# Moving the high-half weight rounding for the pointwise-conv and output-projection slabs from GpSimd to ScalarE

A Trainium2 kernel in raw Bass, reviewed for correctness before it was run.

## The reference

~~~python
import math
import jax, jax.numpy as jnp
from jax import lax
import numpy as np
D_MODEL = 1024
BATCH = 1
SEQ = 512
DEPTH = 2
N_META = 16
C_CONV = D_MODEL
CONV_K = 31
HEAD_DIM = 64
N_HEADS = D_MODEL // (2 * HEAD_DIM)
V_DIM = 2 * HEAD_DIM
Q_W = N_HEADS * 2 * HEAD_DIM
K_W = N_HEADS * 2 * HEAD_DIM
V_W = N_HEADS * V_DIM
GATE_W = 2 * D_MODEL
N_IN = 2 * C_CONV + Q_W + K_W + V_W + GATE_W
SPLITS = (2 * C_CONV, 2 * C_CONV + Q_W, 2 * C_CONV + Q_W + K_W, 2 * C_CONV + Q_W + K_W + V_W)
D_FF = 4 * D_MODEL
ROPE_THETA = 10000.0
BLOCK_Q = 128
NORM_EPS = 1e-6
SUBLN_EPS = 1e-5
kernel_name = 'hybrid_conformer_conv_diff_attn_gated'
def rms_norm(t, g, eps=NORM_EPS):
    t32 = t.astype(jnp.float32)
    y = t32 * lax.rsqrt(jnp.mean(t32 * t32, axis=-1, keepdims=True) + eps)
    return (y * g.astype(jnp.float32)).astype(t.dtype)
def layer_norm(t, g, b, eps=NORM_EPS):
    t32 = t.astype(jnp.float32)
    mu = jnp.mean(t32, axis=-1, keepdims=True)
    var = jnp.mean(jnp.square(t32 - mu), axis=-1, keepdims=True)
    y = (t32 - mu) * lax.rsqrt(var + eps)
    return (y * g.astype(jnp.float32) + b.astype(jnp.float32)).astype(t.dtype)
def rope_tables(n_pos, dim):
    inv = 1.0 / (ROPE_THETA ** (jnp.arange(0, dim, 2, dtype=jnp.float32) / dim))
    ang = jnp.arange(n_pos, dtype=jnp.float32)[:, None] * inv[None, :]
    return jnp.cos(ang), jnp.sin(ang)
def apply_rope(t, cos, sin):
    c = cos[None, :, None, None, :]
    s = sin[None, :, None, None, :]
    t32 = t.astype(jnp.float32)
    t1, t2 = jnp.split(t32, 2, axis=-1)
    return jnp.concatenate([t1 * c - t2 * s, t2 * c + t1 * s], axis=-1).astype(t.dtype)
def causal_depthwise_conv(a, w, b):
    y = lax.conv_general_dilated(a, w.reshape(CONV_K, 1, C_CONV).astype(a.dtype), window_strides=(1,),
                                 padding=[(CONV_K - 1, 0)], dimension_numbers=('NWC', 'WIO', 'NWC'),
                                 feature_group_count=C_CONV)
    return y + b
def diff_attention(q, k, v, lam):
    L = q.shape[1]
    scale = HEAD_DIM ** -0.5
    outs = []
    for i in range(L // BLOCK_Q):
        kend = (i + 1) * BLOCK_Q
        qs = q[:, i * BLOCK_Q:kend]
        ks = k[:, :kend]
        vs = v[:, :kend]
        s = jnp.einsum('bqhcd,bkhcd->bchqk', qs, ks).astype(jnp.float32) * scale
        q_pos = i * BLOCK_Q + jnp.arange(BLOCK_Q)
        k_pos = jnp.arange(kend)
        mask = k_pos[None, :] <= q_pos[:, None]
        s = jnp.where(mask, s, -jnp.inf)
        p = jax.nn.softmax(s, axis=-1)
        a = p[:, 0] - lam * p[:, 1]
        outs.append(jnp.einsum('bhqk,bkhe->bqhe', a.astype(vs.dtype), vs))
    return jnp.concatenate(outs, axis=1)
def setup_inputs(seed: int = 0) -> dict:
    key = jax.random.key(seed)
    ks = jax.random.split(key, 20)
    f32 = jnp.float32
    nrm = lambda k, shape, s: jax.random.normal(k, shape, f32) * s
    return {
        'x': nrm(ks[0], (BATCH, SEQ, D_MODEL), 1.0),
        'meta_tokens': nrm(ks[1], (N_META, D_MODEL), 1.0),
        'norm_mix': 1.0 + nrm(ks[2], (DEPTH, D_MODEL), 0.02),
        'w_in': nrm(ks[3], (DEPTH, D_MODEL, N_IN), D_MODEL ** -0.5),
        'b_glu': nrm(ks[4], (DEPTH, 2 * C_CONV), 0.02),
        'conv_w': nrm(ks[5], (DEPTH, CONV_K, C_CONV), CONV_K ** -0.5),
        'conv_b': nrm(ks[6], (DEPTH, C_CONV), 0.02),
        'conv_ln_g': 1.0 + nrm(ks[7], (DEPTH, C_CONV), 0.02),
        'conv_ln_b': nrm(ks[8], (DEPTH, C_CONV), 0.02),
        'w_pw': nrm(ks[9], (DEPTH, C_CONV, D_MODEL), C_CONV ** -0.5),
        'b_pw': nrm(ks[10], (DEPTH, D_MODEL), 0.02),
        'q_norm': 1.0 + nrm(ks[11], (DEPTH, HEAD_DIM), 0.02),
        'k_norm': 1.0 + nrm(ks[12], (DEPTH, HEAD_DIM), 0.02),
        'lambdas': nrm(ks[13], (DEPTH, 4, HEAD_DIM), 0.1),
        'subln': 1.0 + nrm(ks[14], (DEPTH, V_DIM), 0.02),
        'w_o': nrm(ks[15], (DEPTH, D_MODEL, D_MODEL), D_MODEL ** -0.5),
        'norm_mlp': 1.0 + nrm(ks[16], (DEPTH, D_MODEL), 0.02),
        'w_up': nrm(ks[17], (DEPTH, D_MODEL, D_FF), D_MODEL ** -0.5),
        'w_down': nrm(ks[18], (DEPTH, D_FF, D_MODEL), 0.5 * D_FF ** -0.5),
    }
def reference(x, meta_tokens, norm_mix, w_in, b_glu, conv_w, conv_b, conv_ln_g, conv_ln_b, w_pw, b_pw,
              q_norm, k_norm, lambdas, subln, w_o, norm_mlp, w_up, w_down):
    B, S, D = x.shape
    L = S + N_META
    Lp = -(-L // BLOCK_Q) * BLOCK_Q
    meta = jnp.broadcast_to(meta_tokens[None].astype(x.dtype), (B, N_META, D))
    h = jnp.concatenate([meta, x, jnp.zeros((B, Lp - L, D), x.dtype)], axis=1)
    cos, sin = rope_tables(Lp, HEAD_DIM)
    for l in range(DEPTH):
        lam_init = 0.8 - 0.6 * math.exp(-0.3 * l)
        u = rms_norm(h, norm_mix[l])
        proj = u @ w_in[l]
        glu_in, q, k, v, gates = jnp.split(proj, SPLITS, axis=-1)
        a = glu_in + b_glu[l]
        a = a[..., :C_CONV] * jax.nn.sigmoid(a[..., C_CONV:])
        a = causal_depthwise_conv(a, conv_w[l], conv_b[l])
        a = jax.nn.silu(layer_norm(a, conv_ln_g[l], conv_ln_b[l]))
        y_conv = a @ w_pw[l] + b_pw[l]
        q = apply_rope(rms_norm(q.reshape(B, Lp, N_HEADS, 2, HEAD_DIM), q_norm[l]), cos, sin)
        k = apply_rope(rms_norm(k.reshape(B, Lp, N_HEADS, 2, HEAD_DIM), k_norm[l]), cos, sin)
        v = v.reshape(B, Lp, N_HEADS, V_DIM)
        lp = lambdas[l].astype(jnp.float32)
        lam = jnp.exp(jnp.sum(lp[0] * lp[1])) - jnp.exp(jnp.sum(lp[2] * lp[3])) + lam_init
        o = diff_attention(q, k, v, lam)
        o = rms_norm(o, subln[l], SUBLN_EPS) * (1.0 - lam_init)
        y_attn = o.reshape(B, Lp, D)
        g_conv, g_attn = jnp.split(gates, 2, axis=-1)
        merged = jax.nn.sigmoid(g_conv) * y_conv + jax.nn.sigmoid(g_attn) * y_attn
        h = h + merged @ w_o[l]
        u = rms_norm(h, norm_mlp[l])
        h = h + jnp.square(jax.nn.relu(u @ w_up[l])) @ w_down[l]
    return h[:, N_META:N_META + S]
_drawn_inputs = setup_inputs
def setup_inputs(seed=0):
    import zlib
    import numpy as np
    out = dict(_drawn_inputs(seed))
    spreads = {}
    factors = {'norm_mix': 2.897,
     'b_glu': 5.955,
     'conv_b': 3.32,
     'conv_ln_g': 5.775,
     'conv_ln_b': 6.531,
     'b_pw': 3.861,
     'q_norm': 5.998,
     'k_norm': 7.381,
     'subln': 5.524,
     'norm_mlp': 3.897}
    for name, (base, spread) in spreads.items():
        noise = np.random.default_rng([zlib.crc32(name.encode()), seed]).standard_normal(out[name].shape)
        drawn = base * np.exp(spread * noise) if base else spread * noise
        out[name] = __import__('jax').numpy.asarray(drawn.astype(out[name].dtype))
    for name, factor in factors.items():
        out[name] = (out[name] * factor).astype(out[name].dtype)
    return out
~~~

## The kernel before

This version passed the check below.

Parts that the change does not touch are left out, as marked.

~~~python
import math
from contextlib import ExitStack
import numpy as np
import concourse.bass as bass
from concourse import mybir
ACT = mybir.ActivationFunctionType
ALU = mybir.AluOpType
AX_X = mybir.AxisListType.X
F32 = mybir.dt.float32
F32R = mybir.dt.float32r
BF16 = mybir.dt.bfloat16
I32 = mybir.dt.int32
ds = bass.ds
P = 128
LAYERS = 2
D = 1024
NT = D // P
SEQ = 512
META = 16
T = META + SEQ
TAPS = 31
PAD = TAPS - 1
HEADS = 8
HD = 64
NORM_EPS = 1e-6
SUBLN_EPS = 1e-5
SCALE = HD ** -0.5
MASKED = -1e30
ROPE_THETA = 10000.0
TOK = [(0, META)] + [(META + P * i, P) for i in range(SEQ // P)]
NTOK = len(TOK)
SLAB = NT * 2 * P
N_GLU, N_QKV, N_GATE, N_PW, N_O, N_MLP = 8, 12, 8, 4, 4, 32
S_QKV = N_GLU
S_GATE = S_QKV + N_QKV
S_PW = S_GATE + N_GATE
S_O = S_PW + N_PW
S_MLP = S_O + N_O
SLABS = S_MLP + N_MLP
MLP_ORDER = [("up", 0), ("up", 1), ("down", 0), ("up", 2), ("down", 1), ("up", 3), ("down", 2), ("down", 3)]
A_GLU, A_GATE, A_PW, A_O, A_MLP = 0, 16, 32, 40, 48
A_TILES = A_MLP + 64
V_NMIX, V_NMLP, V_BA, V_BG, V_CB, V_LNG, V_LNB, V_BPW, V_SUB, V_CW = 0, 8, 16, 24, 32, 40, 48, 56, 64, 65
V_N = V_CW + NT * TAPS
R_COS, R_SIN, R_QN, R_KN, R_LAM = 0, NTOK * HD, 2 * NTOK * HD, 2 * NTOK * HD + HD, 2 * NTOK * HD + 2 * HD
R_N = R_LAM + 4 * HD
WIDTH = [META + P * i for i in range(NTOK)]
E_OFF = [1344, 1200, 928, 528, 0]
E_N = 1360
S_AT = {4: 0, 3: 0, 2: 0, 1: 272, 0: 432, "tail": 416}
FRONT = 512
GROUPS = [[2, 1, 0, "tail"], [4], [3]]
EARLY = 11
EARLY_TILES = 6
LATE = [(ch + j, k) for ch in range(0, NT, 2) for k in range(EARLY if ch < EARLY_TILES else 0, TAPS) for j in range(2)]
HEAD_TAPS = range(PAD - META + 1, TAPS)
ROUNDS = [[(1, 1), (2, 1), (3, 1), (4, 1)], [(2, 2), (3, 2), (4, 2), (4, 4)], [(3, 3), (4, 3), (0, 0)],
          [(1, 0), (2, 0), (3, 0), (4, 0)]]
BLOCK = {ij: n for n, ij in enumerate(sum(ROUNDS, []))}
KEYS = [1, 2, 3, 4, 0]
class Count:
    def __init__(self, eng, sem):
        self.eng, self.sem, self.n, self.off = eng, sem, 0, None
    def value(self, back=0):
        return self.n - back if self.off is None else self.off + (self.n - back)
    def mark(self, ins):
        ins.then_inc(self.sem, 1)
        self.n += 1
    def link(self, ins, back=0):
        self.mark(ins)
        if self.off is not None or self.n > back:
            self.eng.wait_ge(self.sem, self.value(back))
    def enter(self, i, per, first=0):
# ... lines 74 to 80 left out
def turns(eng, n, body, chain=None, per=0, peel=False):
    if peel:
        body(0)
    first = int(peel)
    with eng.Fori(first, n) as i:
        if chain:
            chain.enter(i, per, first)
# ... lines 88 to 101 left out
EARLY_GATES = 8
WARM = 22
MATRIX_ORDER = [{"first": "T q T T T k0 T< s00 k1 e00 T> T s01 T< e01 T> T s02 T< e02 T> T T< t00 s10 t01 e10 T> T s11 e11 pv0 T< s12 e12 T> y0 T T< t10 T> t11",
# ... lines 105 to 109 left out
VECTOR_ORDER = [{"zero": "35 rq 1",
# ... lines 111 to 117 left out
def schedule(layer, stage):
# ... lines 119 to 121 left out
    steps, tiles = [], iter(range(len(b_tiles(layer))))
    gates = iter([(k, part) for k in range(EARLY_GATES) for part in range(4)])
    for name in MATRIX_ORDER[layer]["first" if stage == 1 else "last" if stage == 4 else "mid"].split():
        what, arg = name.rstrip("012-<>"), name.lstrip("GTpvqksety")
# ... lines 126 to 161 left out
ROUND = transpose_rounds()
def build(nc, x_t, w_slabs, pvecs, rows_in, ident_in, mask_in, identb_in, out, h_spill, r_rows):
    ctx = ExitStack()
    with ctx:
        sem = lambda name: ctx.enter_context(nc.semaphore(name))
# ... lines 167 to 173 left out
        ROW = T * 4
# ... lines 175 to 247 left out
        psum = ctx.enter_context(nc.psum_tensor("psum", [P, 8, 512], F32))
        S_BANK, T_BANK, CONV_BANK = 2, 4, (6, 7)
        ST_BANK = (6, 7)
        SUM_BANK, SUM_COL = 6, 304
# ... lines 252 to 292 left out
        def rown(ap, i, layer, full=False):
            lo, n, k = (0, T, 2) if full else span(layer)
            return ap[:, ds(i, 1), lo:lo + n].rearrange("p o (a b) -> p (o a) b", a=k)
        def a_wait(eng, layer, slab, tile, k, col):
            if col == 0:
                eng.wait_ge(a_full, k + ((layer * A_TILES + tile) // 2 + 1))
            else:
                eng.wait_ge(w_used, k + (layer * SLABS + slab + 1))
        def a_read(layer, tile, k):
            return k + ((layer * A_TILES + tile) // 2 + 1)
# ... lines 303 to 325 left out
        def conv_tap(layer, first, ch, k, begins, ends):
            w = pvec[:, ds(first * TAPS + (V_CW + ch * TAPS + k), 1)]
            x = xg[:, ds(first + ch, 1), META + k:k + T]
            done = conv[:, ds(first + ch, 1), META:T]
            bank = CONV_BANK[ch % 2]
            acc = psum[:, bank:bank + 1, 0:SEQ]
            if k == 0:
                return nc.vector.tensor_scalar(acc, x, w, pvec[:, ds(first + (V_CB + ch), 1)], ALU.mult, ALU.add)
            return nc.vector.scalar_tensor_tensor(out=done if ends else acc, in0=x, scalar=w, in1=done if begins else acc, op0=ALU.mult, op1=ALU.add)
        def late_taps(chain, layer):
            for ch, k in LATE:
# ... lines 337 to 339 left out
        def _(sp):
            n = LAYERS * SLABS // 2
            slabs = w_slabs.rearrange("(i b) p c -> b i p c", b=2)
            for k, landed in enumerate(h_landed):
# ... lines 344 to 349 left out
            sp.dma_start(w_raw[:, 1, :], slabs[1, 0]).then_inc(w_landed[1], 16)
            with sp.Fori(1, n) as i:
                for b in range(2):
                    sp.wait_ge(w_ready, 2 * i + (b - 1))
                    sp.dma_start(w_raw[:, b, :], slabs[b, ds(i, 1)].rearrange("o p c -> p (o c)")).then_inc(w_landed[b], 16)
            for i in range(NT):
                sp.wait_ge(h_new, (LAYERS - 1) * NT + i + 1)
# ... lines 357 to 359 left out
        def _(pool):
            chain = Count(pool, p_chain)
            def split(b, nth, first=False):
                pool.wait_ge(w_landed[b], 16 * nth + 16)
                if not first:
                    pool.wait_ge(w_used, 2 * nth + (b - 1))
                nc.gpsimd.tensor_tensor(tick[:], ones[:, 0:1], ones[:, 0:1], ALU.mult)
                chain.link(nc.gpsimd.tensor_scalar(w_hi[:, b, :], w_raw[:, b, :], 1.0, 1.0, ALU.mult, ALU.mult))
                for c in range(0, SLAB, P):
                    last = nc.gpsimd.tensor_tensor(w_lo[:, b, c:c + P], w_raw[:, b, c:c + P], w_hi[:, b, c:c + P], ALU.subtract)
                last.then_inc(w_ready, 1)
            def split_low(b, nth, done):
                pool.wait_ge(w_high, done)
                for c in range(0, SLAB, P):
                    last = nc.gpsimd.tensor_tensor(w_lo[:, b, c:c + P], w_raw[:, b, c:c + P], w_hi[:, b, c:c + P], ALU.subtract)
                last.then_inc(w_ready, 1)
            def splits(first, last):
                with pool.Fori(0, last - first) as i:
                    chain.enter(i, 2)
                    for b in range(2):
# ... lines 380 to 401 left out
                    yield
            def turn(layer, pair, x):
                b_read_wait(pool, b_before(layer, pair) + b_of(layer, "qk"[x]))
                nth = (layer * 4 + pair) * 2 + x
                if nth:
                    pool.wait_ge(roped, nth)
                x4 = raw[:, x].rearrange("p t (g d) -> p t g d", d=HD)
                t4 = rtmp[:].rearrange("p t (g d) -> p t g d", d=HD)
                H2 = HD // 2
                nc.gpsimd.tensor_tensor(t4[:, :, :, 0:H2], x4[:, :, :, H2:HD], mid4(tabs[:, x, 1, :, 0:H2], 4), ALU.mult)
                nc.gpsimd.tensor_tensor(t4[:, :, :, H2:HD], x4[:, :, :, 0:H2], mid4(tabs[:, x, 1, :, H2:HD], 4), ALU.mult).then_inc(turned, 1)
            pool.wait_ge(const_ready, 1)
            pool.wait_ge(w_ready, 2)
            done = 1
            for layer in range(LAYERS):
                s0 = layer * SLABS + S_QKV
                splits(done, s0 // 2)
                split(0, s0 // 2)
                split(1, s0 // 2)
                taps = head_taps(layer)
                for s in range(s0 + 2, s0 + N_QKV + 2):
                    pair, x = (s - 2 - s0) // 3, (s - 2 - s0) % 3 - 1
                    if x == 0:
                        if pair:
                            pool.wait_ge(p_ready, layer * HEADS + 2 * pair - 1)
                        turn(layer, pair, 0)
                    elif x == 1:
                        pool.wait_ge(scaled, layer * 4 + pair + 1)
                        turn(layer, pair, 1)
                        if pair < 3:
                            pool.wait_ge(roped, (layer * 4 + pair) * 2 + 2)
                    elif pair in range(1, 4):
                        pool.wait_ge(max_ready, (layer * HEADS + 2 * pair - 2) * 3 + 1)
                    split_low(s % 2, s // 2, layer * N_QKV + s - 1 - s0)
                    if x < 0:
                        for _ in range(4):
                            next(taps, None)
                for _ in taps:
                    pass
                done = (s0 + N_QKV + 2) // 2
            splits(done, LAYERS * SLABS // 2)
        @block.tensor
        def _(pe):
            def a_tile(layer, slot, b, col, src, full=False, waits=None, blocks=range(NT)):
                lo, n, k = (0, T, 2) if full else span(layer)
                n //= k
                for kc in blocks:
                    if waits:
                        pe.wait_ge(waits[0], waits[1] + kc + 1)
                    cut = slice(kc * 2 * P + col * P, kc * 2 * P + col * P + P)
                    for m, (w, part) in enumerate([(w_hi, 0), (w_hi, 1), (w_lo, 0)]):
                        for j in range(k):
                            at0 = lo + j * n
                            last = nc.tensor.matmul(psum[:, 2 * slot + j, 0:n], w[:, b, cut], src[:, part, kc, at0:at0 + n],
                                                    start=(kc == 0 and m == 0), stop=(kc == NT - 1 and m == 2))
                return last
            def warm_up():
                for _ in range(WARM):
                    nc.tensor.matmul(psum[:, SUM_BANK + 1, 0:P], ones[:], ones[:], start=True, stop=True)
            def first_slab():
                for kc in range(NT):
                    if kc == 0:
                        pe.wait_ge(w_part, 1)
                    if kc == NT // 2:
                        pe.wait_ge(w_ready, 1)
                    pe.wait_ge(u_ready, kc + 1)
                    for col in range(2):
                        cut = slice(kc * 2 * P + col * P, kc * 2 * P + col * P + P)
                        for m, (w, part) in enumerate([(w_hi, 0), (w_hi, 1), (w_lo, 0)]):
                            for j in range(2):
                                last = nc.tensor.matmul(psum[:, 2 * col + j, 0:T // 2], w[:, 0, cut], u[:, part, kc, j * T // 2:(j + 1) * T // 2],
                                                        start=(kc == 0 and m == 0), stop=(kc == NT - 1 and m == 2))
                        if kc == NT - 1:
                            last.then_inc(w_used if col else a_full, 1)
            def a_slabs(layer, slab, tile, n_turns, src, ready, full=False, hooks=(), middle=None, begin=None):
                s0, n0 = layer * SLABS + slab, layer * A_TILES + tile
                def body(i, hooks=()):
                    hooks = list(hooks)
                    for b in range(1 if begin and isinstance(i, int) else 0, 2):
                        pe.wait_ge(w_ready, i * 2 + (s0 + b + 1))
                        for col in range(2):
                            third = full and isinstance(i, int) and b == 1 and col == 0
# ... lines 484 to 489 left out
                            else:
                                last = a_tile(layer, 2 if third else col, b, col, src, full, ready if not (b or col) else None)
                            last.then_inc(w_used if col else a_full, 1)
                            if hooks:
                                hooks.pop(0)()
# ... lines 495 to 498 left out
                if n_turns > 1:
                    with pe.Fori(int(bool(hooks or middle or begin)), n_turns) as i:
                        body(i)
            def partition_sums(layer, ready, value, src, full=False, cols=False):
# ... lines 503 to 510 left out
                last.then_inc(st_full, 1)
            def channel_sums(layer, ready, value, srcs, done, begins=True, ends=True):
                lo, n, k = span(layer)
                n //= k
                if ready:
                    pe.wait_ge(ready, value)
                for x, src in enumerate(srcs):
                    for j in range(k):
                        last = nc.tensor.matmul(psum[:, ST_BANK[j], 0:n], ones[:], src[:, lo + j * n:lo + j * n + n],
                                                start=begins and x == 0, stop=ends and x == len(srcs) - 1)
                last.then_inc(done, 1)
            def b_tile(layer, n, b, t, half):
                t0, tn = TOK[t]
# ... lines 524 to 529 left out
                if half != 0:
                    last.then_inc(w_used if t == NTOK - 1 else b_full, 1)
            def t_round(name):
                n = ROUND[name]
# ... lines 534 to 620 left out
            def early_gate(layer, k, part):
                slab, n = layer * SLABS + S_GATE + k // 2, layer * A_TILES + A_GATE + k
                if part == 0:
                    if k % 2 == 0:
# ... lines 625 to 630 left out
                if part == 3:
                    last.then_inc(w_used if k % 2 else a_full, 1)
            pe.wait_ge(const_ready, 1)
            warm_up()
            for layer in range(LAYERS):
# ... lines 636 to 646 left out
                for stage in range(5):
                    tiles, n = b_tiles(layer), b_before(layer, stage)
                    for step, x, *c in schedule(layer, stage):
                        if step == "tile":
                            what, t = tiles[x]
                            slab = layer * SLABS + S_QKV + 3 * stage + "vqk".index(what)
                            pe.wait_ge(w_ready, slab + 1)
                            b_tile(layer, n + x, slab % 2, t, c[0])
# ... lines 655 to 668 left out
                pe.wait_ge(exp_done, (layer + 1) * HEADS * 2 * 3)
                pe.wait_ge(a_free[1], (layer * A_TILES + A_GATE + EARLY_GATES) // 2)
                channel_sums(layer, ln_ready, layer + 1, [r_inv2[:], conv[:, NT - 1, :]], st_full)
                def squares_summed():
# ... lines 673 to 677 left out
                a_slabs(layer, S_GATE + 6, A_GATE + 12, 1, u, None)
                a_slabs(layer, S_PW, A_PW, 2, cact, (cact_ready, layer * NT))
                a_slabs(layer, S_O, A_O, 2, u, (m_ready, layer * NT))
                for k, (what, g) in enumerate(MLP_ORDER):
                    if what == "up":
                        a_slabs(layer, S_MLP + 4 * k, A_MLP + 8 * k, 2, u2, (u_ready, (layer * 2 + 1) * NT))
                        if g == 0:
                            partition_sums(layer, n_summed, layer + 1, sumsq)
                    else:
                        a_slabs(layer, S_MLP + 4 * k, A_MLP + 8 * k, 2, hid[g % 2], (hid_ready, (layer * 4 + g) * NT))
        @block.scalar
        def _(act):
# ... lines 690 to 693 left out
                nc.scalar.mul(dst[:, 0, i, lo:lo + n], h[:, i, lo:lo + n], pvec[:, gain + i:gain + i + 1]).then_inc(u_hi, 1)
                act.wait_ge(u_ready, k)
                nc.scalar.activation(sq[:, par, lo:lo + n], h[:, i, lo:lo + n], ACT.Square).then_inc(n_sq, 1)
            def b_evict(layer, pair, j, what, t):
                n = b_before(layer, pair) + j
                tn = TOK[t][1]
                s = layer * SLABS + S_QKV + 3 * pair + "vqk".index(what)
                if t == NTOK - 1:
                    act.wait_ge(w_used, s + 1)
                else:
                    act.wait_ge(b_full, n + 1 - (layer * N_QKV + 3 * pair + "vqk".index(what)))
                if what == "v":
                    if t == 0 and (layer or pair > 1):
                        before = ("pv", layer, 2 * pair - 3) if pair > 1 else ("pv", layer - 1, HEADS - 1)
                        act.wait_ge(t_full, ROUND[before] + 1)
                        if pair > 1 and 0 in q_tiles(layer):
                            act.wait_ge(t_full, ROUND["o0", layer, 2 * pair - 3] + 1)
                    nc.scalar.mul(v_sb[0:tn, pair % 2, t, :], psum[0:tn, n % 2, 0:2 * P], rs_t[0:tn, t:t + 1]).then_inc(b_free[n % 2], 1)
                else:
                    x = "qk".index(what)
                    if pair == 0:
                        act.wait_ge(raw_clear, layer + 1)
                    if pair:
                        act.wait_ge(t_full, ROUND["k", layer, pair - 1, x] + 1)
                    nc.scalar.copy(raw[0:tn, x, t, :], psum[0:tn, n % 2, 0:2 * P])
                    act.wait_ge(b_free[(n - 1) % 2], (n - 1) // 2 + 1)
                    for g in range(4):
                        last = nc.scalar.activation(squares[0:tn, g, :], psum[0:tn, n % 2, g * HD:(g + 1) * HD], ACT.Square, accum_out=ssq[0:tn, x, 4 * t + g:4 * t + g + 1])
                    last.then_inc(b_free[n % 2], 1)
                if t == NTOK - 1:
                    w_high_part(layer, s + 2)
            def w_high_part(layer, s):
                b = s % 2
                act.wait_ge(w_landed[b], 16 * (s // 2) + 16)
                nc.scalar.copy(w_hi[:, b, :], w_raw[:, b, :]).then_inc(w_high, 1)
            def exps(layer, hh, n):
                step = (layer * HEADS + hh) * 3 + n
                act.wait_ge(max_ready, step + 1)
                if n == 0 and hh:
                    act.wait_ge(t_full, ROUND["p", layer, hh - 1, 3] + 1)
                banks = s_banks(step)
                for c in range(2):
                    x = hh % 2 * 2 + c
                    if n == 1:
                        nc.scalar.activation(e[:, c, E_OFF[4] + FRONT:E_OFF[4] + T], s_tail[:, c, :], ACT.Exp,
                                             bias=nb[:, c, 4:5], scale=q_scale[:, 4, x:x + 1], accum_out=es[:, c, 5:6])
                    for i in GROUPS[n]:
                        if i in q_tiles(layer):
                            tn, w = TOK[i][1], min(WIDTH[i], FRONT)
                            ins = nc.scalar.activation(e[0:tn, c, E_OFF[i]:E_OFF[i] + w], psum[0:tn, banks[c], S_AT[i]:S_AT[i] + w], ACT.Exp,
                                                       bias=nb[0:tn, c, i:i + 1], scale=q_scale[0:tn, i, x:x + 1], accum_out=es[0:tn, c, i:i + 1])
                    ins.then_inc(exp_done, 1)
            def at_evict(layer, hh, half):
                g = layer * HEADS + hh
                if g:
                    act.wait_ge(t_full, ROUND[last_pv(layer, hh)] + 1)
                    if 0 in q_tiles(layer) and hh:
                        act.wait_ge(t_full, ROUND["o0", layer, hh - 1] + 1)
                for r in (2 * half, 2 * half + 1):
                    n = ROUND["p", layer, hh, r]
                    act.wait_ge(t_full, n + 1)
                    k, kn = (2 if r == 2 else 4), (META if r == 3 else P)
                    b0 = BLOCK[ROUNDS[r][0]]
                    last = nc.scalar.copy(a_t[0:kn, b0:b0 + k, :], psum[0:kn, T_BANK + n % 2, 0:k * P].rearrange("p (a b) -> p a b", a=k))
                    if r == 2 and 0 in q_tiles(layer):
                        last = nc.scalar.copy(a_t[0:META, BLOCK[0, 0], 0:META], psum[0:META, T_BANK + n % 2, 2 * P:2 * P + META])
                    last.then_inc(t_free[n % 2], 1)
            def o_evict(layer, hh):
# ... lines 762 to 773 left out
            def row_evict(layer):
                for name, t0, tn in [("r", META, SEQ), ("r0", 0, META)]:
                    if t0 or 0 in q_tiles(layer):
                        n = ROUND[name, layer]
                        act.wait_ge(t_full, n + 1)
                        announce(act, nc.scalar.copy(o_sq[0:HEADS, t0:t0 + tn], psum[0:HEADS, T_BANK + n % 2, 0:tn]), t_free[n % 2], n // 2 + 1)
                lo, n, k = span(layer)
                act.dma_start(r_rows[:, lo:lo + n], o_sq[0:HEADS, lo:lo + n]).then_inc(r_out, 16)
# ... lines 782 to 788 left out
            def qk_evict(layer, pair, name, head):
                x = "qk".index(name)
                if head == 0:
                    n = ROUND["meta", layer, pair]
                    act.wait_ge(t_full, n + 1)
                    x0 = 0 if 0 in q_tiles(layer) else 1
                    nc.scalar.copy(qk[:, x0:2, :, 0, 0:META], psum[:, T_BANK + n % 2, 2 * x0 * META:4 * META].rearrange("p (x h m) -> p x h m", x=2 - x0, h=2)).then_inc(qk_hi, 1)
                for hh in range(2) if head is None else [head]:
                    n = ROUND[name, layer, pair, hh]
                    act.wait_ge(t_full, n + 1)
                    nc.scalar.copy(qk[:, x, hh, 0, META:T], psum[:, T_BANK + n % 2, :]).then_inc(qk_hi, 1)
            for layer in range(LAYERS):
                lo, n, k = span(layer)
                if layer == 0:
                    act.dma_start(pvec[:], pvecs[layer]).then_inc(pv_landed, 16)
                    act.wait_ge(const_ready, 1)
                    nc.scalar.copy(first_act[:], ones[:, 0:1])
                    act.wait_ge(pv_landed, 16)
                    for i in range(NT):
                        if i in (2, 4):
                            half = slice((i // 2 - 1) * SLAB // 2, i // 2 * SLAB // 2)
                            act.wait_ge(half_landed if i == 2 else w_landed[0], 16)
                            nc.scalar.copy(w_hi[:, 0, half], w_raw[:, 0, half]).then_inc(w_first, 1)
                        act.wait_ge(h_landed[i // 2], 16)
                        nc.scalar.mul(u[:, 0, i, :], h[:, i, :], pvec[:, V_NMIX + i:V_NMIX + i + 1]).then_inc(u_hi, 1)
                    for i in range(NT):
                        nc.scalar.activation(sq_of[i], h[:, i, :], ACT.Square).then_inc(x_sq, 1)
                    act.wait_ge(w_landed[1], 16)
                    nc.scalar.copy(w_hi[:, 1, :], w_raw[:, 1, :]).then_inc(w_first, 1)
                if layer == 0:
                    act.dma_start(rows[:], rows_in[layer]).then_inc(rows_landed, 16)
                act.wait_ge(ms_ready, layer + 1)
                nc.scalar.activation(r_inv[:], r_inv2[:], ACT.Sqrt).then_inc(sqrt_ready, 1)
                with act.Fori(0, NT // 2) as i:
                    for j in range(2):
                        act.wait_ge(a_free[0], a_read(layer, A_GLU, i * 2 + j))
                        nc.scalar.activation(glu_s[:, j, :], glu_g[:, j, :], ACT.Sigmoid, bias=pvec[:, ds(i * 2 + (V_BG + j), 1)]).then_inc(glu_sig, 1)
                act.wait_ge(lam_in, layer + 1)
                nc.scalar.activation(lam[:, 0:2], lam[:, 0:2], ACT.Exp).then_inc(lam_exp, 1)
                for stage in range(5):
                    for step, x, *c in schedule(layer, stage):
                        if step == "tile" and c[0] != 0:
                            b_evict(layer, stage, x, *b_tiles(layer)[x])
                        elif step in ("q", "k"):
                            qk_evict(layer, x, step, c[0] if c else None)
                        elif step == "e":
                            exps(layer, x, c[0])
                        elif step == "t":
                            at_evict(layer, x, c[0])
                        elif step == "pv":
                            o_evict(layer, x)
                def gate_sigmoid(first, last):
                    for k in range(first, last):
                        act.wait_ge(a_free[k % 2], a_read(layer, A_GATE, k // 2))
                        nc.scalar.activation(sg[:, k, lo:lo + n], sg[:, k, lo:lo + n], ACT.Sigmoid).then_inc(gate_out, 1)
                gate_sigmoid(0, EARLY_GATES - 1)
                for i in range(NT):
                    act.wait_ge(centred, layer * NT + i + 1)
                    if i >= 4:
                        act.wait_ge(sq_used, layer * (NT - 1) + i - 3)
                    nc.scalar.activation(ln_sq[:, i % 4, lo:lo + n], conv[:, i, lo:lo + n], ACT.Square).then_inc(squared, 1)
                gate_sigmoid(EARLY_GATES - 1, EARLY_GATES)
                act.wait_ge(var_ready, layer + 1)
                nc.scalar.activation(ln_t[:, lo:lo + n], ln_mean[:, lo:lo + n], ACT.Sqrt).then_inc(dev_ready, 1)
                row_evict(layer)
                gate_sigmoid(EARLY_GATES, EARLY_GATES + 2)
                for i in range(NT):
                    act.wait_ge(silu_in, layer * NT + i + 1)
                    link(nc.scalar.activation(conv[:, i, lo:lo + n], conv[:, i, lo:lo + n], ACT.Silu,
                                              bias=pvec[:, V_LNB + i:V_LNB + i + 1], scale=pvec[:, V_LNG + i:V_LNG + i + 1]))
                    nc.scalar.copy(cact[:, 0, i, lo:lo + n], conv[:, i, lo:lo + n]).then_inc(silu_hi, 1)
                    if i == 1:
                        rows_spread(layer)
                gate_sigmoid(EARLY_GATES + 2, 2 * NT)
                act.wait_ge(cact_ready, (layer + 1) * NT)
                act.dma_start(h[:], h_spill if layer else x_t).then_inc(reloaded, 16)
                with act.Fori(0, NT // 2) as i:
                    for j in range(2):
                        act.wait_ge(m_in, i * 2 + (layer * NT + j + 1))
                        nc.scalar.copy(u[:, 0, ds(i * 2 + j, 1), lo:lo + n].rearrange("p o n -> p (o n)"), m_tmp[:, j, lo:lo + n]).then_inc(m_hi, 1)
                k0 = (layer * 2 + 1) * NT
                for i in range(NT):
                    act.wait_ge(a_free[i % 2], a_read(layer, A_O, i // 2))
                    norm_tile(i, k0 + i, i % 2, layer, V_NMLP, u2)
                for kk, (what, g) in enumerate(MLP_ORDER):
                    if what == "up":
                        r0 = (layer * 4 + g) * NT
                        def body(i):
                            for j in range(2):
                                a_wait(act, layer, S_MLP + 4 * kk, A_MLP + 8 * kk, i, j)
                                if r0 or not isinstance(i, int):
                                    act.wait_ge(hid_ready, i * 2 + (r0 + j - 1))
                                nc.scalar.activation(row(relu[:, j, :], layer), a_ps(layer, j), ACT.Relu).then_inc(a_free[j], 1)
                                act.wait_ge(a_free[j], a_read(layer, A_MLP + 8 * kk, i))
                                nc.scalar.activation(hid[g % 2][:, 0, ds(i * 2 + j, 1), lo:lo + n].rearrange("p o n -> p (o n)"),
                                                     relu[:, j, lo:lo + n], ACT.Square).then_inc(hid_hi, 1)
                        turns(act, NT // 2, body, peel=not r0)
                    elif g == 3 and layer + 1 < LAYERS:
                        act.wait_ge(u_ready, (layer * 2 + 2) * NT)
                        act.dma_start(pvec[:], pvecs[layer + 1]).then_inc(pv_landed, 16)
                        act.dma_start(rows[:], rows_in[layer + 1]).then_inc(rows_landed, 16)
                        act.wait_ge(pv_landed, 16 * (layer + 2))
                        for ch in range(NT):
                            act.wait_ge(h_new, layer * NT + ch + 1)
                            nc.scalar.mul(u[:, 0, ch, :], h[:, ch, :], pvec[:, V_NMIX + ch:V_NMIX + ch + 1]).then_inc(u_hi, 1)
                            nc.scalar.activation(sq_of[ch], h[:, ch, :], ACT.Square).then_inc(x_sq, 1)
                            act.dma_start(h_spill[:, ch, :], h[:, ch, :]).then_inc(spilled, 16)
        @block.vector
        def _(dve):
            chain = Count(dve, v_chain)
            link = chain.link
            V = nc.vector
            def input_low(layer, i):
                dve.wait_ge(u_hi, layer * 2 * NT + i + 1)
                V.scalar_tensor_tensor(out=u[:, 1, i, :], in0=h[:, i, :], scalar=pvec[:, V_NMIX + i:V_NMIX + i + 1], in1=u[:, 0, i, :],
                                       op0=ALU.mult, op1=ALU.subtract).then_inc(u_ready, 1)
# ... lines 905 to 924 left out
            def rope_stats(layer, pair):
                G = 4 * NTOK
# ... lines 927 to 1021 left out
            def gate(layer, k):
                a_wait(dve, layer, S_GATE, A_GATE, k // 2, k % 2)
                slot = 0 if k < EARLY_GATES else k % 2
                V.tensor_tensor(row(sg[:, k, :], layer), a_ps(layer, slot), row(r_inv[:], layer), ALU.mult).then_inc(a_free[k % 2], 1)
            V.memset(ones[:], 1.0).then_inc(const_ready, 1)
# ... lines 1027 to 1029 left out
            for layer in range(LAYERS):
# ... lines 1031 to 1033 left out
                if layer == 0:
                    def first_low(b, part, cut, done):
                        dve.wait_ge(w_first, part)
                        V.tensor_tensor(w_lo[:, b, cut], w_raw[:, b, cut], w_hi[:, b, cut], ALU.subtract).then_inc(done, 1)
                    for i in range(NT):
                        if i == 2:
# ... lines 1040 to 1184 left out
                for ch in range(NT):
                    j, k = ch % 2, ch + (layer * NT + 1)
                    a_wait(dve, layer, S_PW, A_PW, ch // 2, j)
                    announce(dve, V.scalar_tensor_tensor(out=row(m_tmp[:, j, :], layer), in0=a_ps(layer, j), scalar=pvec[:, V_BPW + ch:V_BPW + ch + 1],
                                                         in1=row(sg[:, 2 * ch, :], layer), op0=ALU.add, op1=ALU.mult), a_free[j], a_read(layer, A_PW, ch // 2))
                    dve.wait_ge(v_chain, chain.value())
                    announce(dve, V.tensor_tensor(m_tmp[:, j, lo:lo + n], m_tmp[:, j, lo:lo + n], g_tmp[:, j, lo:lo + n], ALU.add), m_in, k)
                    if ch < NT - 1:
                        gated(ch + 1)
                    dve.wait_ge(m_hi, k)
                    announce(dve, V.tensor_tensor(u[:, 1, ch, lo:lo + n], m_tmp[:, j, lo:lo + n], u[:, 0, ch, lo:lo + n], ALU.subtract), m_ready, k)
                dve.wait_ge(reloaded, 16 * (layer + 1))
# ... lines 1197 to 1214 left out
                for kk, (what, g) in enumerate(MLP_ORDER):
# ... lines 1216 to 1229 left out
                    else:
                        if g == 3 and layer + 1 < LAYERS:
                            dve.wait_ge(pv_landed, 16 * (layer + 2))
                            for ch in range(NT):
                                a_wait(dve, layer, S_MLP + 4 * kk, A_MLP + 8 * kk, ch // 2, ch % 2)
                                announce(dve, V.tensor_tensor(row(down_tmp[:], layer), a_ps(layer, ch % 2), row(r_inv2[:], layer), ALU.mult), a_free[ch % 2], a_read(layer, A_MLP + 8 * kk, ch // 2))
                                announce(dve, V.tensor_tensor(rown(h, ch, layer), rown(h, ch, layer), row(down_tmp[:], layer), ALU.add), h_new, layer * NT + ch + 1)
# ... lines 1237 to 1244 left out
                        def down_body(i):
                            for j in range(2):
                                ch = i * 2 + j
                                a_wait(dve, layer, S_MLP + 4 * kk, A_MLP + 8 * kk, i, j)
                                announce(dve, V.tensor_tensor(row(down_tmp[:], layer), a_ps(layer, j), row(r_inv2[:], layer), ALU.mult), a_free[j], a_read(layer, A_MLP + 8 * kk, i))
                                ins = V.tensor_tensor(rown(h, ch, layer), rown(h, ch, layer), row(down_tmp[:], layer), ALU.add)
# ... lines 1251 to 1255 left out
def kernel(**inputs):
# ... lines 1257 to 1291 left out
    rep = lambda v: np.tile(v.reshape(1, -1), (P, 1))
# ... lines 1293 to 1297 left out
    for name, a in [("x_t", x_t), ("w_slabs", w_slabs), ("pvecs", pvecs), ("rows", rows), ("ident", ident), ("mask", mask), ("identb", ident.astype(ml_dtypes.bfloat16))]:
        arrays[name] = np.ascontiguousarray(a)
        args.append(nc.dram_tensor(name, arrays[name].shape, mybir.dt.from_np(arrays[name].dtype), kind="ExternalInput").ap())
    out = nc.dram_tensor("out", (P, NT, SEQ), F32, kind="ExternalOutput").ap()
    spill = nc.dram_tensor("h_spill", (P, NT, T), F32, kind="Internal").ap()
    rows_dram = nc.dram_tensor("r_rows", (HEADS, T), F32, kind="Internal").ap()
# ... lines 1304 to 1307 left out
~~~

## The change

The weight splitter on GpSimd makes a rounded high half and a residual low half for most slabs. For most of the query, key and value slabs, ScalarE already makes the high half and GpSimd only subtracts. This version extends that division of work to the four `S_PW` and four `S_O` slabs. ScalarE makes their high halves between the gate sigmoids, the merge copies and the MLP norm tiles, so that GpSimd is less often the stage that holds TensorE back. The ScalarE merge loop is unrolled so that the copies can be placed between its trips.

~~~diff
--- before.py
+++ after.py
@@ -36,8 +36,9 @@
 S_PW = S_GATE + N_GATE
 S_O = S_PW + N_PW
 S_MLP = S_O + N_O
 SLABS = S_MLP + N_MLP
+N_HIGH = N_QKV + N_PW + N_O
 MLP_ORDER = [("up", 0), ("up", 1), ("down", 0), ("up", 2), ("down", 1), ("up", 3), ("down", 2), ("down", 3)]
 A_GLU, A_GATE, A_PW, A_O, A_MLP = 0, 16, 32, 40, 48
 A_TILES = A_MLP + 64
 V_NMIX, V_NMLP, V_BA, V_BG, V_CB, V_LNG, V_LNB, V_BPW, V_SUB, V_CW = 0, 8, 16, 24, 32, 40, 48, 56, 64, 65
@@ -431,15 +432,19 @@
                         if pair < 3:
                             pool.wait_ge(roped, (layer * 4 + pair) * 2 + 2)
                     elif pair in range(1, 4):
                         pool.wait_ge(max_ready, (layer * HEADS + 2 * pair - 2) * 3 + 1)
-                    split_low(s % 2, s // 2, layer * N_QKV + s - 1 - s0)
+                    split_low(s % 2, s // 2, layer * N_HIGH + s - 1 - s0)
                     if x < 0:
                         for _ in range(4):
                             next(taps, None)
                 for _ in taps:
                     pass
-                done = (s0 + N_QKV + 2) // 2
+                splits((s0 + N_QKV + 2) // 2, (layer * SLABS + S_PW) // 2)
+                for m in range(N_PW + N_O):
+                    s = layer * SLABS + S_PW + m
+                    split_low(s % 2, s // 2, layer * N_HIGH + N_QKV + m + 1)
+                done = (layer * SLABS + S_MLP) // 2
             splits(done, LAYERS * SLABS // 2)
         @block.tensor
         def _(pe):
             def a_tile(layer, slot, b, col, src, full=False, waits=None, blocks=range(NT)):
@@ -723,8 +728,10 @@
                 if t == NTOK - 1:
                     w_high_part(layer, s + 2)
             def w_high_part(layer, s):
                 b = s % 2
+                if s >= layer * SLABS + S_PW:
+                    act.wait_ge(w_used, s - 1)
                 act.wait_ge(w_landed[b], 16 * (s // 2) + 16)
                 nc.scalar.copy(w_hi[:, b, :], w_raw[:, b, :]).then_inc(w_high, 1)
             def exps(layer, hh, n):
                 step = (layer * HEADS + hh) * 3 + n
@@ -858,17 +865,25 @@
                                               bias=pvec[:, V_LNB + i:V_LNB + i + 1], scale=pvec[:, V_LNG + i:V_LNG + i + 1]))
                     nc.scalar.copy(cact[:, 0, i, lo:lo + n], conv[:, i, lo:lo + n]).then_inc(silu_hi, 1)
                     if i == 1:
                         rows_spread(layer)
-                gate_sigmoid(EARLY_GATES + 2, 2 * NT)
+                gate_sigmoid(EARLY_GATES + 2, EARLY_GATES + 5)
+                s0 = layer * SLABS + S_PW
+                w_high_part(layer, s0)
+                gate_sigmoid(EARLY_GATES + 5, EARLY_GATES + 7)
+                w_high_part(layer, s0 + 1)
+                gate_sigmoid(EARLY_GATES + 7, 2 * NT)
                 act.wait_ge(cact_ready, (layer + 1) * NT)
                 act.dma_start(h[:], h_spill if layer else x_t).then_inc(reloaded, 16)
-                with act.Fori(0, NT // 2) as i:
-                    for j in range(2):
-                        act.wait_ge(m_in, i * 2 + (layer * NT + j + 1))
-                        nc.scalar.copy(u[:, 0, ds(i * 2 + j, 1), lo:lo + n].rearrange("p o n -> p (o n)"), m_tmp[:, j, lo:lo + n]).then_inc(m_hi, 1)
+                for i in range(NT):
+                    if i % 2:
+                        w_high_part(layer, s0 + 2 + i // 2)
+                    act.wait_ge(m_in, layer * NT + i + 1)
+                    nc.scalar.copy(u[:, 0, i, lo:lo + n], m_tmp[:, i % 2, lo:lo + n]).then_inc(m_hi, 1)
                 k0 = (layer * 2 + 1) * NT
                 for i in range(NT):
+                    if i in (1, 3):
+                        w_high_part(layer, s0 + 6 + i // 2)
                     act.wait_ge(a_free[i % 2], a_read(layer, A_O, i // 2))
                     norm_tile(i, k0 + i, i % 2, layer, V_NMLP, u2)
                 for kk, (what, g) in enumerate(MLP_ORDER):
                     if what == "up":
~~~

## The check

The check is the build for the chip, then a run in the instruction-level simulator with its race detector on. The run must end, and the outputs must be finite and agree with the reference within bounds. The ways it can end:

A. it passes
B. a data race: two accesses to the same memory (SBUF, PSUM or DRAM) that nothing orders, a PSUM bank conflict among them
C. a semaphore race: a wait that different increments can meet, or an increment or clear that is not ordered with a wait and can change what the wait sees
D. deadlock or hang: instructions wait on each other for ever, whether the build finds the cycle, the simulator stops, or the run times out
E. NaN or inf turns up in an output or on the way
F. wrong values: finite, but they differ from the reference by more than the check allows
G. a read of memory that was never written or still holds another tile's data, or an access out of bounds
H. the build refuses the kernel: no space, an operand or instruction that the hardware rules do not allow, or a check of the builder such as low-precision accumulation
I. the chip stops the program with an error

## The review, before the run

**Slab arithmetic.** `S_QKV`=8, `S_GATE`=20, `S_PW`=28, `S_O`=32, `S_MLP`=36, `SLABS`=68.
- In layer 0, GpSimd now does `splits(1,4)`, two single splits (slabs 8, 9), `split_low` for 10..21, `splits(11,14)` for 22..27, and `split_low` for 28..35. It then sets `done`=18.
- In layer 1 it does `splits(18,38)` for 36..75, slabs 76 and 77, low halves 78..89, `splits(45,48)` for 90..95, low halves 96..103, and `done`=52. The final call is `splits(52,68)`.
- Every slab is split once, in order, and every halved bound is even. `w_ready` keeps its meaning of slab index plus one.

**`w_high` counts.** ScalarE gives 12 increments from `b_evict` and 8 new ones per layer, which equals `N_HIGH`=20. The new calls are `s0`, `s0+1`, then `s0+2..s0+5` at i=1,3,5,7 of the merge, then `s0+6`, `s0+7` at i=1,3 of the norm loop. This is GpSimd's order. It waits for `layer*20+12+m+1`, and the QKV wait was rebased to `N_HIGH` as well. ScalarE is the only engine shown raising `w_high`.

**`w_hi` reuse.** `act.wait_ge(w_used, s - 1)` means slab s-2, the last user of buffer b, has been consumed. TensorE had waited for `w_ready` before reading it, so GpSimd's earlier `w_hi` write and subtraction are also ordered. The QKV calls do not take this branch (largest s is 21 < 28). They still have `act.wait_ge(w_used, s + 1)` in `b_evict`.

**`w_lo` and `w_raw`.** `split_low` has no `w_used` or `w_landed` wait of its own. It inherits both through `w_high`, because ScalarE waited for both first. The next load into `w_raw[b]` waits for `w_ready`, which follows both readers. The later MLP `split` writes `w_hi` after GpSimd has seen ScalarE's increment.

**Deadlock, the place of least trust.** ScalarE now blocks on TensorE in the middle of its stream.
- `s0` needs slab 26 (gate tiles 12, 13). Tile 13 needs slot 1 freed by `gate(11)`, and ScalarE has already waited for that in sigmoids 10..12.
- `s0+1` needs slab 27. Tile 15 needs `gate(13)`, already waited for in sigmoids 13, 14. Neither gate slab depends on a new `w_high`.
- Merge i=1 needs PW tiles 0, 1 from slab 28, which is ready. At i=3, PW tile 3 needs tile 1 evacuated; that is VectorE's first step at ch=1, and it needs only `m_hi` of ch=0. i=5 and i=7 repeat this with slabs 30 and 31, whose high halves were made at i=1 and i=3.
- Slabs 32 and 33 (O tiles 0..3) are prepared at i=5 and i=7. Norm i=1 waits for slab 32. Norm i=3 waits for slab 33, whose tile 3 needs O tile 1 evacuated; `norm_tile(1)` already waited for that. Slabs 34 and 35 are then made before norm tiles 4 and 6 need them.
- In every case the awaited slab's high half was issued earlier in ScalarE's stream.

**Unrolled merge loop.** `layer*NT+i+1` equals the old `i*2+(layer*NT+j+1)`. `m_tmp[:, i % 2]` and `u[:, 0, i]` address the same tiles. `m_hi` still rises once per tile, and VectorE waits for it before `m_tmp` is reused. The loop used no chained counter.

**Sigmoids.** The ranges 10..12, 13..14 and 15 cover the old 10..15 in the same order, so `gate_out` counts are unchanged.

**`h` reload.** It stays behind `cact_ready`.

**Numerics and layout.** ScalarE's copy into `w_hi` is the one already used for QKV. The low half is still `w_raw - w_hi`, taken from the value actually stored. No new buffer, PSUM bank or shape appears.

**Residual doubt.** It lies in the omitted VectorE ordering and the omitted chain bookkeeping. The new calls use the same helpers in the same pattern.

Chances: A 91%, B 2.5%, C 1%, D 3.5%, E 0.3%, F 0.8%, G 0.3%, H 0.5%, I 0.1%.

Forecast: A

## The result

The version passed the check. It also gave the right result on a Trainium2 chip.

## Which parts matter

Each of these was run through the same check:

- the change without its part at lines 727 to 727 (from `act.wait_ge(w_landed[b], 16 * (s // 2) + 16)`) of the kernel before: failed with a data race ("RaceCondition: Single-core race (core 0) / WRITE(w_hi_90) without proper synchronization with prior op READ(w_hi_90) which is PE instruction #3562, but this WRITE is only synchronized with PE instructions through #3558. / Prior Instruction I-5038 :  PE Matmult out=[dt.float32@psum_set+1536:[[4096, 128], [1, 264]]] in=[dt.float32r@u_51_set+4488:[[8448, 128], [1, 264]], dt.float32r@w_hi_90_set+128:[[4096, 128], [1, 128]]] start_tensor_calc=False stop_tensor_calc=False tile_size=(128, 128) tile_position=(0, 0) ")
- the change without its part at lines 862 to 871 (from `gate_sigmoid(EARLY_GATES + 2, 2 * NT)`) of the kernel before: deadlocked ("DeadlockException: Deadlock detected! / simulate(): machine quiescent with 18 timeline(s) still parked — deadlock: /   core 0 I-15597: parked on SemWait { wait: SyncWait { sync_type: semaphore, id: 117, ant_name: Some("a_full"), wait_mode: sem_ge_imm, wait_value: Some(17), wait_reg: None }, receive_overhead_ns: 7 }")

## Why

The change keeps GpSimd as the maker of `w_lo` and the source of `w_ready` for slabs 28 to 35 of each layer. ScalarE now writes their `w_hi`. Three things have to hold: ScalarE must not overwrite a half that TensorE still reads, the `w_high` counts must meet GpSimd's waits, and ScalarE's new blocking wait must not close a cycle.

**Overwriting `w_hi`.** Before the change, GpSimd's `split` guarded the buffer with `pool.wait_ge(w_used, 2 * nth + (b - 1))`. The new guard is `act.wait_ge(w_used, s - 1)`, which means slab s-2, the last user of buffer b, is consumed. The QKV path already had the same value: `b_evict` waits for `w_used` at `s + 1` and then calls `w_high_part(layer, s + 2)`.

The run without the new guard failed with a data race: a `WRITE(w_hi_90)` against a TensorE read, "only synchronized with PE instructions through #3558". The read at `w_hi_90_set+128` is buffer 0, first block, second column. This fits the placement of the calls. Before slab 28's call, ScalarE has waited for gate tile 12, the first column of slab 26, but not for tile 13. Before slab 34's call at `i == 1`, it has likewise waited only for the first column of slab 32. Counted from the start of TensorE's stream, #3558 is the last matmul of gate tile 12, so the message caught the first of the two.

**`w_lo` and `w_raw`.** `split_low` waits only for `w_high`. ScalarE's increment follows its waits for `w_used` and `w_landed`, so GpSimd inherits both. The next load of `w_raw` waits for `w_ready`, which comes after both readers.

**Counts.** Each layer raises `w_high` 12 times in `b_evict` and 8 times in the new calls, which equals `N_HIGH`. GpSimd waits for `layer * N_HIGH + N_QKV + m + 1`, in the same slab order. Had the QKV wait kept `layer * N_QKV`, layer 1 would have asked for 13 upward where 21 upward is needed, and GpSimd could have subtracted too early (not run).

The run without the part from `gate_sigmoid(EARLY_GATES + 2, 2 * NT)` deadlocked. In code order:
- ScalarE no longer has slab 28's call ahead of the merge copies, where it waits for `m_in`.
- GpSimd reaches `split_low` for slab 28 and waits for `w_high` at 13, after only 12 increments.
- TensorE waits for `w_ready` before slab 28.
- VectorE, at ch=0 of the `A_PW` loop, waits for `a_full` at 32//2+1 = 17, the quoted value.

VectorE waits for TensorE, TensorE for GpSimd, GpSimd for the absent increment, and ScalarE for VectorE.

**Placement.** The calls for slabs 28 and 29 wait for slabs 26 and 27, whose high halves GpSimd makes in `splits` with no wait on `w_high`. From slab 30 on, the slab that each call waits for had its high half issued earlier in ScalarE's stream. In the merge, slab 31's call at i=3 needs the second column of slab 29. That needs VectorE's evacuation at ch=1, which follows `dve.wait_ge(m_hi, k)` for ch=0. ScalarE gives that at i=0. Putting slab 31's call ahead of copy 0 would make ScalarE wait for TensorE, TensorE for VectorE, and VectorE for copy 0 (not run).

**Numerics.** The low half is still `w_raw - w_hi`, taken from the value stored, so it absorbs whichever engine's rounding made the high half.

**Not settled.** TensorE's slot waits are in omitted lines and are inferred. No run moved a single call, and none shows whether the kernel became faster.

## On a chip

The version also gave the right result on a Trainium2 chip, so the simulator's verdict on values was borne out there. That one result does not show whether moving the copies saves time, and nothing shown measures it.

## The review in hindsight

The forecast was right. Two steps decided it. The first read `act.wait_ge(w_used, s - 1)` as "slab s-2, the last user of buffer b, has been consumed" and then showed that `split_low` inherits this wait through `w_high`. The run without that line gave the race it prevents.

The second was the trip-by-trip walk of ScalarE's new blocking points, ending in "the awaited slab's high half was issued earlier in ScalarE's stream". The count of 12 + 8 = `N_HIGH` also fits the second run, where the missing calls left GpSimd short.

One sentence goes too far: "In every case" does not hold for the calls for slabs 28 and 29, because GpSimd makes the high halves of slabs 26 and 27. The review's own "Neither gate slab depends on a new `w_high`" covers those two, so its conclusion stands. The review could have pointed out that `b_evict`'s wait at `s + 1` before `w_high_part(layer, s + 2)` is the same number as the new wait. That shows at once why only the new callers need it.

## What to carry to other kernels

When the writer of a double buffer moves to another engine, carry over its wait on the last reader. An engine that has waited for one column's result is not thereby ordered after the second column's reads of the same buffer. Check that increments per layer equal the stride in the consumer's wait, and that every awaited increment has an emitter, placed ahead of any wait of its producer that depends on that increment. A missing one stops the whole chain, and the quoted waiter can be several engines away.
